# A change to a kernel

A Trainium2 kernel in Tile. Each change is traced through the code before it is run; then its result is given, and at the end why.

## The inputs

From the reference program:

~~~python
D_MODEL = 1024
BATCH = 1
SEQ = 4096
DEPTH = 1
D_MIX = D_MODEL
NORM_EPS = 1e-6
GLA_HEADS = 4
GLA_DK = 64
GLA_DV = 128
GLA_KW = GLA_HEADS * GLA_DK
GLA_VW = GLA_HEADS * GLA_DV
GLA_GATE_RANK = 16
GLA_TAU = 16.0
GLA_CHUNK = 64
RWKV_HEAD = 64
RWKV_W = D_MIX - GLA_VW
RWKV_HEADS = RWKV_W // RWKV_HEAD
RWKV_DECAY_RANK = 64
RWKV_A_RANK = 64
RWKV_GN_EPS = 64e-5
GLA_SPLITS = (GLA_KW, GLA_KW, GLA_VW, GLA_GATE_RANK, GLA_VW)
RWKV_SHIFT_SPLITS = (RWKV_W, RWKV_W, RWKV_W, RWKV_DECAY_RANK, RWKV_A_RANK)
GLA_IN = sum(GLA_SPLITS)
RWKV_SHIFT_W = sum(RWKV_SHIFT_SPLITS)
RWKV_IN = RWKV_SHIFT_W + RWKV_W
IN_WIDTH = GLA_IN + RWKV_IN
kernel_name = "hymba_gla_rwkv7_hybrid"
_drawn_inputs = setup_inputs
def setup_inputs(seed: int = 0) -> dict:
    key = jax.random.key(seed)
    ks = jax.random.split(key, 20)
    n = jax.random.normal
    L = DEPTH
    return {
        "x": n(ks[0], (BATCH, SEQ, D_MODEL), jnp.float32),
        "norm_w": 1.0 + 0.05 * n(ks[1], (L, D_MODEL), jnp.float32),
        "w_in": n(ks[2], (L, D_MODEL, IN_WIDTH), jnp.float32) * D_MODEL ** -0.5,
        "gla_gate_up": n(ks[3], (L, GLA_GATE_RANK, GLA_KW), jnp.float32) * GLA_GATE_RANK ** -0.5,
        "gla_gate_bias": 0.1 * n(ks[4], (L, GLA_KW), jnp.float32),
        "gla_norm_w": 1.0 + 0.05 * n(ks[5], (L, GLA_DV), jnp.float32),
        "rwkv_mu": jax.random.uniform(ks[6], (L, RWKV_SHIFT_W), jnp.float32),
        "rwkv_w0": jax.random.uniform(ks[7], (L, RWKV_W), jnp.float32, -6.0, -1.0),
        "rwkv_w_up": 0.1 * n(ks[8], (L, RWKV_DECAY_RANK, RWKV_W), jnp.float32),
        "rwkv_a0": 0.1 * n(ks[9], (L, RWKV_W), jnp.float32),
        "rwkv_a_up": 0.1 * n(ks[10], (L, RWKV_A_RANK, RWKV_W), jnp.float32),
        "rwkv_k_k": 0.85 + 0.05 * n(ks[11], (L, RWKV_W), jnp.float32),
        "rwkv_k_a": 1.0 + 0.05 * n(ks[12], (L, RWKV_W), jnp.float32),
        "rwkv_r_k": 0.1 * n(ks[13], (L, RWKV_HEADS, RWKV_HEAD), jnp.float32),
        "rwkv_ln_w": 1.0 + 0.05 * n(ks[14], (L, RWKV_W), jnp.float32),
        "rwkv_ln_b": 0.02 * n(ks[15], (L, RWKV_W), jnp.float32),
        "w_out": n(ks[16], (L, D_MIX, D_MODEL), jnp.float32) * D_MIX ** -0.5,
        "final_norm_w": 1.0 + 0.05 * n(ks[17], (D_MODEL,), jnp.float32),
    }
def setup_inputs(seed=0):
    import zlib
    import numpy as np
    out = dict(_drawn_inputs(seed))
    spreads = {}
    factors = {'gla_gate_bias': 3.511,
     'gla_norm_w': 2.685,
     'rwkv_w_up': 4.182,
     'rwkv_a0': 4.006,
     'rwkv_k_k': 3.057,
     'rwkv_k_a': 2.926,
     'rwkv_ln_w': 3.357,
     'rwkv_ln_b': 7.878}
    for name, (base, spread) in spreads.items():
        noise = np.random.default_rng([zlib.crc32(name.encode()), seed]).standard_normal(out[name].shape)
        drawn = base * np.exp(spread * noise) if base else spread * noise
        out[name] = __import__('jax').numpy.asarray(drawn.astype(out[name].dtype))
    for name, factor in factors.items():
        out[name] = (out[name] * factor).astype(out[name].dtype)
    return out
~~~

## The kernel

This version passes the check below.

~~~python
import math
from contextlib import ExitStack
import concourse.bass as bass
import concourse.tile as tile
from concourse import bass_isa, mybir
from concourse.masks import make_identity
from concourse._compat import with_exitstack
F32 = mybir.dt.float32
F16 = mybir.dt.float16
I32 = mybir.dt.int32
U8 = mybir.dt.uint8
AF = mybir.ActivationFunctionType
ALU = mybir.AluOpType
AX = mybir.AxisListType
PSUM = bass.MemoryType.PSUM
DRAM = bass.MemoryType.DRAM
P = 128
DM = 1024
KT = 8
TB = 512
C = 64
NW = {"r": 4, "g": 3, "o": 2}
NSA = 1
NXR = 2
NEWTON = {"a": "a", "g": "a", "c": "c"}
NM = {"g": 5, "r": 5}
STEP = 4
LAG = 2.3
XL = 0.0
PB = {"inr": 1, "ing": 1, "ino": 1, "ch": 1, "y": 1, "ab": 2, "g": 1}
NC = TB // C
DECAY = math.exp(-0.5)
W_WA = 0
W_R, W_RK, W_RV, W_RG = 1, 5, 9, 13
W_Q, W_K, W_V, W_GG = 17, 19, 21, 25
NWT = 29
PK_MU = 0
PK_W0 = 13
PK_A0 = 17
PK_KK = 21
PK_KA = 25
PK_RK = 29
PK_LW = 33
PK_LB = 37
PK_GB = 41
PK_GN = 43
PK_NW = 44
PK_FN = 52
NPK = 60
CK_BONES = 0
CK_GONES = 32
CK_C64 = 64
CK_MC = 128
CK_MG = 256
CK_SM = 384
CK_GM = 896
NCK = 1408
@with_exitstack
def hymba_kernel(ctx, tc, xT, wt, wg, wo, wua, gup, pk, ck, out):
    nc = tc.nc
    nc.scalar.preload_act_table_set("exp_and_others")
    NT = out.shape[1]
    NB = NT // TB
    one = ctx.enter_context(tc.tile_pool(name="one", bufs=1))
    wp = ctx.enter_context(tc.tile_pool(name="wp", bufs=1))
    big = ctx.enter_context(tc.tile_pool(name="big", bufs=1))
    un = ctx.enter_context(tc.tile_pool(name="un", bufs=1))
    rt = ctx.enter_context(tc.tile_pool(name="rt", bufs=1))
    dr = ctx.enter_context(tc.tile_pool(name="dr", bufs=1, space=DRAM))
    psp = ctx.enter_context(tc.tile_pool(name="psp", bufs=1, space=PSUM))
    TABLES = ("pkt", "scl", "invs", "hinv", "mu_s", "omu_s", "carry", "wosc", "woinv", "gnh")
    now = [0.0]
    streams = []
    ready, used, busy = {}, {}, {}
    def parts(ap):
        if ap.tensor.name.rsplit("_", 1)[0] in TABLES:
            return []
        if ap.space == DRAM:
            return [(ap.tensor.name, 0)]
        a = ap.start_partition()
        return [(ap.tensor.name, h) for h in range(a // 64, (a + ap.shape[0] - 1) // 64 + 1)]
    def place(eng, t, d):
        q = busy.setdefault(eng, [])
        while q and q[0][1] < now[0] - 100:
            q.pop(0)
        i = 0
        for i, (a, e) in enumerate(q):
            if t + d <= a:
                break
            t = max(t, e)
        else:
            i = len(q)
        q.insert(i, (t, t + d))
        return t
    def account(eng, out, ins, d, lag):
        rdy = lambda k: (lambda r: r[0] - 0.1 if r[1] == eng and eng in "VSG" else r[0])(ready.get(k, (0.0, "")))
        t = max([0.0] + [rdy(k) for a in ins for k in parts(a)]
                + [used.get(k, 0.0) for k in parts(out)]
                + [rdy(k) for k in parts(out) if eng != "T"])
        if eng == "T":
            t = max(t, now[0])
            now[0] = t + d
        else:
            t = place(eng, t, d)
        for a in ins:
            for k in parts(a):
                used[k] = max(used.get(k, 0.0), t + d + 0.1)
        for k in parts(out):
            ready[k] = (t + d + lag, eng)
    RATE = {"V": (0.07, 1 / 960), "S": (0.2, 1 / 1400), "G": (0.07, 1.6 / 960)}
    class Engine:
        def __init__(self, name, eng):
            self.name, self.eng = name, eng
        def __getattr__(self, op):
            f = getattr(self.eng, op)
            def call(*a, **kw):
                aps = [x for x in list(a) + list(kw.values()) if isinstance(x, bass.AP)]
                if aps:
                    o, ins = aps[0], aps[1:]
                    n = max(math.prod(x.shape) // max(x.shape[0], 1) for x in aps)
                    if self.name == "T":
                        r = ins[-1] if op == "matmul" else ins[0]
                        n = math.prod(r.shape) // r.shape[0] if op == "matmul" else r.shape[0]
                        account("T", o, ins, n * (4 if r.dtype == F32 else 1) / 2400, 0.25)
                    elif self.name == "D":
                        b = math.prod(o.shape) * (2 if o.dtype == F16 else 4)
                        account("D", o, ins, max(0.06, b / 3.6e5), LAG)
                    else:
                        fix, per = RATE[self.name]
                        account(self.name, o, ins, fix + n * per, 0.2)
                return f(*a, **kw)
            return call
    def after(*what):
        t = 0.0
        for x in what:
            if isinstance(x, tuple):
                r = ring.get((x[0], F32))
                for i in range(x[1] if r else 0):
                    y = r[1][(r[0] + i) % len(r[1])]
                    t = max([t] + [used.get(k, 0.0) for k in parts(y)])
            else:
                t = max([t] + [ready.get(k, (0.0, ""))[0] for k in parts(x)])
        return t
    def spawn(gen, prio):
        streams.append([prio, 0.0, None, gen])
    def run():
        while streams:
            can = [s for s in streams if s[2] is None or s[2]()]
            go = [s for s in can if s[1] <= now[0]]
            if not go:
                now[0] = min(s[1] for s in can)
                continue
            s = min(go, key=lambda s: s[0])
            try:
                y = next(s[3])
            except StopIteration:
                streams.remove(s)
                continue
            s[1], s[2] = (now[0], y) if callable(y) else (y, None)
    V, S, G, T, D = (Engine(n, e) for n, e in (("V", nc.vector), ("S", nc.scalar), ("G", nc.gpsimd), ("T", nc.tensor), ("D", nc.sync)))
    ring = {}
    def sb(pool, shape, dt, tag, bufs=1):
        key = (tag, dt)
        if key not in ring:
            ring[key] = [0, [pool.tile(shape, dt, tag=f"{tag}_{i}", name=f"{tag}_{i}") for i in range(bufs)]]
        r = ring[key]
        t = r[1][r[0] % len(r[1])]
        r[0] += 1
        return t
    def tmp():
        return sb(rt, [P, TB], F32, "xr", NXR)
    f4 = lambda t: t.rearrange("p (c t) -> p c t", c=4)
    f3 = lambda t: t.rearrange("p (c t) -> p c t", c=NC)
    xp = [[sb(big, [P, 2, 2, TB], F16, f"x16_{i}_{k}") for k in range(KT // 2)] for i in range(2)]
    x16 = [[x[k // 2][:, k % 2] for k in range(KT)] for x in xp]
    mfree = {k: [sb(big, [P, TB], F32, f"mg{k}{i}") for i in range(n)] for k, n in NM.items()}
    xfirst = (mfree["g"] + mfree["r"])[:KT]
    wot = lambda: sb(wp, [P, 2, KT, P], F16, "wo", NW["o"])
    for k in range(KT):
        D.dma_start(xfirst[k], xT[P * k:P * k + P, 0:TB])
    pkt = sb(one, [P, NPK], F32, "pkt")
    D.dma_start(pkt, pk)
    mc = sb(one, [P, 4, P], U8, "mc")
    mg = sb(one, [P, 4, P], U8, "mg")
    bones = sb(one, [P, 32], F32, "bones")
    gones = sb(one, [P, 32], F32, "gones")
    c64 = sb(one, [P, 64], F32, "c64")
    smask = sb(one, [P, TB], U8, "smask")
    gmask = sb(one, [P, TB], U8, "gmask")
    D.dma_start(bones, ck[:, CK_BONES:CK_BONES + 32])
    D.dma_start(gones, ck[:, CK_GONES:CK_GONES + 32])
    D.dma_start(c64, ck[:, CK_C64:CK_C64 + 64])
    ident = sb(one, [P, P], F32, "ident")
    make_identity(nc, ident)
    wuat = sb(one, [P, 512], F32, "wuat")
    D.dma_start(wuat, wua)
    gupt = sb(one, [P, 256], F32, "gupt")
    G.memset(gupt, 0.0)
    for g in range(4):
        D.dma_start(gupt[32 * g:32 * g + 16, :], gup)
    half_p = sb(one, [P, 12], F32, "half_p")
    V.tensor_scalar_mul(half_p, pkt[:, PK_W0:PK_W0 + 12], 0.5)
    hka = sb(one, [P, 8], F32, "hka")
    V.tensor_scalar_mul(hka[:, 0:4], pkt[:, PK_KA:PK_KA + 4], 0.5)
    V.tensor_scalar(hka[:, 4:8], pkt[:, PK_KA:PK_KA + 4], -0.5, 1.0, ALU.mult, ALU.add)
    omu = sb(one, [P, 13], F32, "omu")
    V.tensor_scalar(omu, pkt[:, PK_MU:PK_MU + 13], -1.0, 1.0, ALU.mult, ALU.add)
    mu_s = sb(one, [P, 13], F32, "mu_s")
    omu_s = sb(one, [P, 13], F32, "omu_s")
    invs = sb(one, [P, 32], F32, "invs")
    hinv = sb(one, [P, 32], F32, "hinv")
    carry = sb(one, [P, 13], F32, "carry")
    V.memset(carry, 0.0)
    gnh = sb(one, [P, 4], F32, "gnh")
    Sst = [sb(one, [P, 64], F32, f"Sst{p}") for p in range(4)]
    Gst = [sb(one, [P, P], F32, f"Gst{j}") for j in range(2)]
    for t in Sst + Gst:
        G.memset(t, 0.0)
    NBUF = 2
    De = [sb(un, [P, NC, P], F32, f"De{i}") for i in range(NBUF)]
    Do = [sb(un, [P, NC, P], F32, f"Do{i}") for i in range(NBUF)]
    Nb = [sb(un, [P, NC, P], F32, f"Nb{i}") for i in range(NBUF)]
    TT = [sb(un, [P, NC, 64], F32, f"TT{i}") for i in range(NBUF)]
    SC = [sb(un, [P, 4, P], F32, f"SC{i}") for i in range(1)]
    for i in range(NBUF):
        G.memset(De[i], 0.0)
        V.memset(Do[i], 0.0)
        G.memset(Nb[i], 0.0)
        V.memset(TT[i], 0.0)
    G.memset(SC[0], 0.0)
    def pow2(mx, s_out, i_out):
        b = sb(rt, [P, 4], F32, "pw", 4)
        V.tensor_scalar_max(b[:, 0:1], mx, 1e-30)
        V.tensor_scalar(b[:, 1:2].bitcast(I32), b[:, 0:1].bitcast(I32), 0x7F800000, None, ALU.bitwise_and)
        V.tensor_scalar(s_out.bitcast(I32), b[:, 1:2].bitcast(I32), -1.0, float(268 << 23), ALU.mult, ALU.add)
        V.tensor_scalar(i_out.bitcast(I32), b[:, 1:2].bitcast(I32), float(-(14 << 23)), None, ALU.add)
    def absmax_scale(src, s_out, i_out):
        m = sb(rt, [P, 2], F32, "am", 4)
        V.tensor_reduce(m[:, 0:1], src, op=ALU.max, axis=AX.XY if len(src.shape) == 3 else AX.X, apply_absolute_value=True)
        G.partition_all_reduce(m[:, 1:2], m[:, 0:1], P, bass_isa.ReduceOp.absmax)
        pow2(m[:, 1:2], s_out, i_out)
    raws = [xp[1][i].rearrange("p k a t -> p (k a t)").bitcast(F32).rearrange("p (k t) -> p k t", k=KT) for i in range(4)]
    hls = [wot(), wot()]
    wdr = [dr.tile([2, P, KT, P], F16, tag=f"wdr{i}", name=f"wdr{i}") for i in range(NWT + KT)]
    wgs = sb(one, [P, 2, KT, 32], F16, "wgs")
    scl = sb(one, [P, 40], F32, "scl")
    wosc = sb(one, [P, KT], F32, "wosc")
    woinv = sb(one, [P, KT], F32, "woinv")
    nwx = sb(one, [P, 10], F32, "nwx")
    split_done = set()
    def split(src, sc, h, l):
        S.activation(h, src, AF.Copy, scale=sc)
        V.scalar_tensor_tensor(l, src, sc, h, ALU.mult, ALU.subtract)
    def get_w(i, st="g"):
        if i not in split_done:
            yield lambda: i in split_done
        if st == "o":
            if done["W"] < NWT + KT:
                yield lambda: done["W"] == NWT + KT
            w = wot()
            w = [w[:, 0], w[:, 1]]
        else:
            w = [sb(wp, [P, KT, P], F16, "w" + st, NW[st]) for _ in range(2)]
        for a in range(2):
            D.dma_start(w[a], wdr[i][a])
        return w
    def load_raw(n, i):
        D.dma_start(raws[n % 4], wt[i] if i < NWT else wo[i - NWT])
    def split_w(n, i):
        raw, hl = raws[n % 4], hls[n % 2]
        if i >= NWT:
            k = i - NWT
            absmax_scale(raw, wosc[:, k:k + 1], woinv[:, k:k + 1])
            split(raw, wosc[:, k:k + 1], hl[:, 0], hl[:, 1])
        else:
            iv = invs[:, i:i + 1]
            absmax_scale(raw, scl[:, i:i + 1], iv)
            split(raw, scl[:, i:i + 1], hl[:, 0], hl[:, 1])
            V.tensor_scalar(iv, iv, nwx[:, 9:10], 0.125 if W_Q <= i < W_K else 1.0, ALU.mult, ALU.mult)
            if W_R <= i < W_RG or i == W_WA:
                j = i - 1 if i else 12
                V.tensor_tensor(mu_s[:, j:j + 1], pkt[:, j:j + 1], iv, ALU.mult)
                V.tensor_tensor(omu_s[:, j:j + 1], omu[:, j:j + 1], iv, ALU.mult)
            elif i >= W_GG or W_RG <= i < W_Q:
                V.tensor_scalar_mul(hinv[:, i:i + 1], iv, 0.5)
                if i >= W_GG:
                    h = i - W_GG
                    V.tensor_tensor(gnh[:, h:h + 1], hinv[:, i:i + 1], pkt[:, PK_GN:PK_GN + 1], ALU.mult)
        D.dma_start(wdr[i].rearrange("a p k t -> p a (k t)"), hl.rearrange("p a k t -> p a (k t)"))
        split_done.add(i)
        done["W"] += 1
    def w_order():
        a = [W_WA] + [w + p for p in range(4) for w in (W_RK, W_R, W_RV, W_RG)]
        g = [x for j in range(2) for x in (W_K + j, W_Q + j, W_V + 2 * j, W_V + 2 * j + 1, W_GG + 2 * j, W_GG + 2 * j + 1)]
        o = []
        while a or g:
            o += a[:3] + g[:2]
            a, g = a[3:], g[2:]
        return o + [NWT + n for n in range(KT)]
    def newton(src, mul, add, mx, st):
        v = sb(rt, [P, P], F32, "nv" + NEWTON[st])
        y = sb(rt, [P, P], F32, "ny" + st)
        t = sb(rt, [P, P], F32, "nt" + NEWTON[st])
        if mx is not None:
            V.tensor_scalar_max(v, src, mx)
        else:
            V.tensor_scalar(v, src, mul, add, ALU.mult, ALU.add)
        V.tensor_scalar(t.bitcast(I32), v.bitcast(I32), 1, None, ALU.logical_shift_right)
        V.tensor_scalar(y.bitcast(I32), t.bitcast(I32), -1.0, float(0x5F1FFFF9), ALU.mult, ALU.add)
        for a, c in ((-0.703952253, 1.681913948), (-0.5, 1.5000003)):
            V.tensor_tensor(t, y, y, ALU.mult)
            V.scalar_tensor_tensor(t, t, a, v, ALU.mult, ALU.mult)
            V.scalar_tensor_tensor(y, t, c, y, ALU.add, ALU.mult)
        return y
    def stat_mm(ps, ones, src):
        for g in range(4):
            T.matmul(ps[32 * g:32 * g + 32, 0:P], lhsT=ones, rhs=src[:, P * g:P * g + P], start=True, stop=True)
    def bcast(rows, heads, o, st):
        d = sb(dr, [heads, 4, P], F32, "bcd" + st, 2)
        if heads == 2:
            D.dma_start(d.rearrange("h g t -> g h t"), rows[0:P:16])
        else:
            D.dma_start(d[0], rows[0:P:32])
        n = P // heads
        D.dma_start(o, d.rearrange("h g t -> h (g t)").unsqueeze(1).broadcast_to((heads, n, TB)))
    def pbank(tag):
        return sb(psp, [P, TB], F32, tag, PB[tag])
    def x_block(b):
        acc = sb(rt, [P, TB], F32, "xacc")
        for k in range(KT):
            xr = sb(rt, [P, TB], F32, "xr", NXR)
            if b > 0:
                D.dma_start(xr, xT[P * k:P * k + P, TB * b:TB * b + TB])
            x = xr if b > 0 else xfirst[k]
            if k == 0:
                S.activation(acc, x, AF.Square)
            else:
                S.activation(xr, x, AF.Square)
                (G if b > 0 else V).tensor_tensor(acc, acc, xr, ALU.add)
        yield after(acc, ("ino", 1))
        ps = pbank("ino")
        stat_mm(ps, gones, acc)
        y = newton(ps[:, 0:P], 1.0 / DM, 1e-6, None, "g")
        rb = sb(rt, [P, TB], F32, "xacc")
        bcast(y, 1, rb, "x")
        xs = x16[b % 2]
        for k in range(KT):
            if b > 0:
                t = sb(rt, [P, TB], F32, "xr", NXR)
                D.dma_start(t, xT[P * k:P * k + P, TB * b:TB * b + TB])
            else:
                t = xfirst[k]
            V.scalar_tensor_tensor(t, t, nwx[:, k:k + 1], rb, ALU.mult, ALU.mult)
            S.copy(xs[k][:, 0, :], t)
            V.tensor_tensor(xs[k][:, 1, :], t, xs[k][:, 0, :], ALU.subtract)
        done["X0"] += 1
        yield now[0]
    def proj(w, xs, st="g"):
        yield after(w[0], xs[STEP - 1], ("in" + st, 1))
        ps = pbank("in" + st)
        for n, (a, c) in enumerate(((0, 0), (0, 1), (1, 0))):
            for k in range(KT):
                if k % STEP == 0 and n + k > 0:
                    yield after(w[a], xs[k + STEP - 1])
                T.matmul(ps, lhsT=w[a][:, k, :], rhs=xs[k][:, c, :], start=(n == 0 and k == 0), stop=(n == 2 and k == KT - 1))
        return ps
    def shift(ps, j, o):
        a = sb(rt, [P, TB + 1], F32, "sa", NSA)
        S.copy(a[:, 0:1], carry[:, j:j + 1])
        S.activation(a[:, 1:TB + 1], ps, AF.Copy, scale=mu_s[:, j:j + 1])
        V.scalar_tensor_tensor(o, ps, omu_s[:, j:j + 1], a[:, 0:TB], ALU.mult, ALU.add)
        S.copy(carry[:, j:j + 1], a[:, TB:TB + 1])
        return o
    lo, hi = slice(0, 64), slice(64, 128)
    def rwkv_ab(u, p, b, xs, WA):
        de, do, nb, tt = De[u % NBUF], Do[u % NBUF], Nb[u % NBUF], TT[u % NBUF]
        cs_ = slice(P * p, P * p + P)
        tA = lambda tag, n=1: sb(rt, [P, TB], F32, tag, n)
        rk = shift((yield from proj((yield from get_w(W_RK + p, "r")), xs, "r")), 4 + p, tA("rk"))
        rn = tA("rn")
        S.activation(rn, rk, AF.Square, scale=pkt[:, PK_KK + p:PK_KK + p + 1])
        yield after(("ab", 1))
        pz = pbank("ab")
        T.matmul(pz, lhsT=wuat[0:64, cs_], rhs=WA[0:64, :], start=True, stop=True)
        E = tA("E")
        S.activation(E, pz, AF.Tanh, scale=0.5, bias=half_p[:, p:p + 1])
        G.tensor_scalar(E, E, 0.5, 0.5, ALU.mult, ALU.add)
        V.tensor_tensor_scan(E, smask, E, 0.0, ALU.mult, ALU.add)
        EP = sb(rt, [P, NC, C + 1], F32, "EP", 1)
        G.memset(EP[:, :, 0:1], 1.0)
        S.activation(EP[:, :, 1:C + 1], f3(E), AF.Exp, scale=-DECAY)
        S.activation(E, E, AF.Exp, scale=DECAY)
        EM = f3(E)
        PC = sb(rt, [P, NC, 1], F32, "PC", 3)
        V.tensor_copy(PC, EP[:, :, C:C + 1])
        yield after(("ab", 1))
        pa = pbank("ab")
        T.matmul(pa, lhsT=wuat[64:128, cs_], rhs=WA[64:128, :], start=True, stop=True)
        ta = tA("ta")
        S.activation(ta, pa, AF.Tanh, scale=0.5, bias=half_p[:, 4 + p:5 + p])
        kf = tA("kf")
        G.tensor_scalar(kf, ta, hka[:, p:p + 1], hka[:, 4 + p:5 + p], ALU.mult, ALU.add)
        V.tensor_tensor(kf, kf, rk, ALU.mult)
        yield after(rn, ("ab", 1))
        pst = pbank("ab")
        stat_mm(pst, bones, rn)
        bcast(newton(pst[:, 0:P], None, None, 1e-24, "a"), 2, rn, "a")
        V.scalar_tensor_tensor(rn, rk, pkt[:, PK_KK + p:PK_KK + p + 1], rn, ALU.mult, ALU.mult)
        V.scalar_tensor_tensor(ta, ta, 1.0, rn, ALU.add, ALU.mult)
        r = shift((yield from proj((yield from get_w(W_R + p, "r")), xs, "r")), p, tA("r"))
        bk = sb(un, [P, NC, P], F32, "bk", 2)
        yield lambda: done["C"] >= u - 1
        for q_, d_ in ((lo, de), (hi, do)):
            V.tensor_tensor(d_[q_, :, 64:128], f3(r)[q_], EP[q_, :, 1:C + 1], ALU.mult)
        for q_, ob, ok in ((lo, lo, hi), (hi, hi, lo)):
            V.tensor_tensor(bk[q_, :, ok], f3(kf)[q_], EM[q_], ALU.mult)
        V.scalar_tensor_tensor(r, r, pkt[:, PK_RK + p:PK_RK + p + 1], kf, ALU.mult, ALU.mult)
        for q_, d_ in ((lo, de), (hi, do)):
            V.tensor_tensor(d_[q_, :, 0:64], f3(rn)[q_], EP[q_, :, 0:C], ALU.mult)
        for q_, ob, ok in ((lo, lo, hi), (hi, hi, lo)):
            V.scalar_tensor_tensor(bk[q_, :, ob], f3(ta)[q_], -0.5, EM[q_], ALU.mult, ALU.mult)
        v = shift((yield from proj((yield from get_w(W_RV + p, "r")), xs, "r")), 8 + p, tA("v"))
        yield after(r, ("ab", 1))
        pst = pbank("ab")
        stat_mm(pst, bones, r)
        brow = sb(rt, [P, P], F32, "brow", 1)
        S.copy(brow, pst[:, 0:P])
        bv = tA("bv", 2)
        bcast(brow, 2, bv, "b")
        V.tensor_tensor(bv, bv, v, ALU.mult)
        yield after(bk, de, do, ("ab", 2))
        for c0 in range(0, NC, 4):
            pe = f4(pbank("ab"))
            po = f4(pbank("ab"))
            for i in range(4):
                T.matmul(pe[:, i, :], lhsT=bk[0:64, c0 + i, :], rhs=de[0:64, c0 + i, :], start=True, stop=True)
                T.matmul(po[:, i, :], lhsT=bk[64:128, c0 + i, :], rhs=do[64:128, c0 + i, :], start=True, stop=True)
            cc = slice(c0, c0 + 4)
            V.copy_predicated(nb[0:64, cc, :], mc[0:64], pe[0:64])
            V.copy_predicated(nb[64:128, cc, :], mc[64:128], po[64:128])
            V.copy_predicated(de[64:128, cc, :], mc[64:128], pe[64:128])
            V.copy_predicated(do[0:64, cc, :], mc[0:64], po[0:64])
            yield after(("ab", 2))
        F = sb(rt, [P, 1024], F32, "f4", 1).rearrange("p (k t) -> p k t", k=32)
        nd = sb(dr, [4, NC, 32, 32], F32, "nd", 2)
        for q in range(4):
            h = 32 * (q % 2)
            D.dma_start(nd[q].rearrange("c j i -> j c i"), nb[32 * q:32 * q + 32, :, h:h + 32])
        D.dma_start(F, nd.rearrange("q c j i -> (q c) (j i)").unsqueeze(0).broadcast_to((4, 32, 1024)))
        Tc = sb(rt, [P, 8, 32], F32, "Tc", 1)
        tm = sb(rt, [P, 8, 32], F32, "tm", 1)
        G.memset(Tc, 0.0)
        for g in range(4):
            G.memset(Tc[32 * g:32 * g + 32].rearrange("p m i -> p (m i)")[:, g:256:36], 1.0)
        for j in range(31):
            m, w = j // 4 + 1, 31 - j
            G.tensor_tensor(tm[:, :m, :w], Tc[:, :m, j:j + 1].broadcast_to((P, m, w)),
                            F[:, j:j + 1, j + 1:].broadcast_to((P, m, w)), ALU.mult)
            G.tensor_tensor(Tc[:, :m, j + 1:], Tc[:, :m, j + 1:], tm[:, :m, :w], ALU.add)
        td = sb(dr, [8, 4, 32, 32], F32, "td", 2)
        for g in range(4):
            D.dma_start(td[:, g].rearrange("m q i -> q m i"), Tc[32 * g:32 * g + 32])
        for q in range(4):
            h = 32 * (q % 2)
            D.dma_start(tt[32 * q:32 * q + 32, :, h:h + 32],
                              td[:, :, NC * q:NC * q + NC].rearrange("m g c i -> (m g) c i"))
        for c0 in range(0, NC, 4):
            yield after(("ab", 1))
            pt = f4(pbank("ab"))
            for i in range(4):
                T.transpose(pt[:, i, :], bk[:, c0 + i, :], ident)
            S.copy(bk[:, c0:c0 + 4, :], pt)
        yield after(v, ("ab", 1))
        sv = sb(un, [P, NC, 2, 64], F32, "sv", 2)
        pv = pbank("ab").rearrange("p (c t) -> p c t", c=NC)
        for c in range(NC):
            t_ = slice(C * c, C * c + C)
            T.matmul(pv[64:128, c, :], lhsT=v[0:64, t_], rhs=c64[0:64, :], start=True, stop=True)
            T.matmul(pv[0:64, c, :], lhsT=v[64:128, t_], rhs=c64[64:128, :], start=True, stop=True)
        S.copy(sv[64:128, :, 0, :], pv[64:128])
        S.copy(sv[0:64, :, 1, :], pv[0:64])
        i = W_RG + p
        pg = yield from proj((yield from get_w(i, "r")), xs, "r")
        tg = tA("rgs", 2)
        S.activation(tg, pg, AF.Tanh, scale=hinv[:, i:i + 1])
        V.scalar_tensor_tensor(tg, tg, 1.0, pg, ALU.add, ALU.mult)
        units[u] = (de, do, nb, tt, sv, bk, PC, bv, tg)
        done["A"] += 1
    def rwkv_c(p, b, mgt, st_):
        de, do, nb, tt, sv, bkt, PC, bv, tg = st_
        Ta = sb(rt, [P, NC, 32], F32, "Ta", 1)
        Vs = sb(rt, [P, NC, 32], F32, "Vs", 1)
        yield after(tt, nb)
        for q0 in (0, 64):
            V.transpose(Ta[q0:q0 + 32], tt[q0:q0 + 32, :, 0:32])
        yield after(Ta, ("y", 1))
        pl = pbank("y").rearrange("p (a c t) -> p a c t", a=2, c=NC)
        for c in range(NC):
            for q0 in (0, 64):
                T.matmul(pl[q0 + 32:q0 + 64, 0, c, :], lhsT=nb[q0:q0 + 32, c, 32:64], rhs=Ta[q0:q0 + 32, c, :],
                         start=True, stop=True)
        for q0 in (0, 64):
            V.tensor_copy(Vs[q0 + 32:q0 + 64], pl[q0 + 32:q0 + 64, 0])
        yield after(Vs)
        for c in range(NC):
            for q0 in (0, 64):
                T.matmul(pl[q0:q0 + 32, 1, c, :], lhsT=Vs[q0 + 32:q0 + 64, c, :], rhs=tt[q0 + 32:q0 + 64, c, 32:64],
                         start=True, stop=True)
        for q0 in (0, 64):
            S.copy(tt[q0:q0 + 32, :, 32:64], pl[q0:q0 + 32, 1])
        yield after(tt, bkt, sv, ("y", 1))
        py = pbank("y").rearrange("p (c t) -> p c t", c=NC)
        st = Sst[p]
        S.copy(sv[0:64, 0, 0, :], st[0:64])
        V.tensor_copy(sv[64:128, 0, 1, :], st[64:128])
        dd = ((lo, de, 0), (hi, do, 1))
        for c in range(NC):
            pc = pbank("ch").rearrange("p (a t) -> p a t", a=8)
            for q_, d_, e in dd:
                T.matmul(pc[q_, 0, :], lhsT=d_[:, c, 0:64], rhs=sv[:, c, e, :], start=True, stop=True)
            us = sb(rt, [P, 64], F32, "us", 2)
            S.copy(us, pc[:, 0, :])
            for q_, d_, e in dd:
                T.matmul(py[q_, c, :], lhsT=sv[:, c, e, :], rhs=d_[:, c, 64:128], start=True, stop=False)
            psd = sb(rt, [P, 64], F32, "psd", 2)
            for q_, d_, e in dd:
                S.activation(psd[q_], sv[q_, c, e, :], AF.Copy, scale=PC[q_, c])
            yield after(us) + XL
            for q_, d_, e in dd:
                T.matmul(pc[q_, 1, :], lhsT=tt[q_, c, :], rhs=us[q_], start=True, stop=True)
            S.copy(sv[lo, c, 0, :], pc[lo, 1, :])
            S.copy(sv[hi, c, 1, :], pc[hi, 1, :])
            yield after(sv) + XL
            for q_, d_, e in dd:
                T.matmul(pc[q_, 2, :], lhsT=bkt[:, c, q_], rhs=sv[:, c, e, :], start=True, stop=True)
            for q_, d_, e in dd:
                T.matmul(py[q_, c, :], lhsT=sv[q_, c, e, :], rhs=nb[q_, c, 64:128], start=False, stop=True)
            for q_, d_, e in dd:
                dst = sv[q_, c + 1, e, :] if c < NC - 1 else st[q_]
                V.scalar_tensor_tensor(dst, pc[q_, 2, :], PC[q_, c], psd[q_], ALU.mult, ALU.add)
            yield after(sv, ("ch", 1)) + XL
        y = sb(rt, [P, TB], F32, "cy")
        rs = sb(rt, [P, TB], F32, "crs")
        S.copy(y, py.rearrange("p c t -> p (c t)"))
        S.activation(rs, y, AF.Square)
        yield after(rs, ("ch", 1))
        pst = pbank("ch")
        stat_mm(pst, bones, rs)
        bcast(newton(pst[:, 0:P], 1.0 / 64, 64e-5, None, "c"), 2, rs, "c")
        V.tensor_tensor(y, y, rs, ALU.mult)
        V.scalar_tensor_tensor(y, y, pkt[:, PK_LW + p:PK_LW + p + 1], bv, ALU.mult, ALU.add)
        i = W_RG + p
        G.tensor_scalar(y, y, pkt[:, PK_LB + p:PK_LB + p + 1], hinv[:, i:i + 1], ALU.add, ALU.mult)
        yield lambda: len(mfree["r"]) > 0
        mgt[4 + p] = mfree["r"].pop(0)
        V.tensor_tensor(mgt[4 + p], y, tg, ALU.mult)
        absmax(mgt, 4 + p)
        done["C"] += 1
    def gla_lr(xs):
        yield after(wgs, xs[KT - 1], ("g", 1))
        pr = pbank("g")
        for n, (a, c) in enumerate(((0, 0), (0, 1), (1, 0))):
            for k in range(2):
                for g in range(4):
                    T.matmul(pr[32 * g:32 * g + 32, :], lhsT=wgs[:, a, 2 * g + k, :], rhs=xs[2 * g + k][:, c, :],
                             start=(n == 0 and k == 0), stop=(n == 2 and k == 1))
                yield now[0]
        glr = sb(rt, [P, TB], F32, "glr")
        S.activation(glr, pr, AF.Copy, scale=invs[:, NWT:NWT + 1])
        return glr
    gla = {}
    def gla_proj(j, b, xs):
        n = 2 * b + j
        tG = lambda tag, n=1: sb(rt, [P, TB], F32, tag, n)
        g = gla[n] = {}
        i = W_K + j
        pkk = yield from proj((yield from get_w(i)), xs)
        yield lambda: done["GE"] > n
        ki = g["ki"] = f4(tG("ki"))
        V.scalar_tensor_tensor(ki, f4(pkk), invs[:, i:i + 1], g["bc"], ALU.mult, ALU.mult)
        i = W_Q + j
        pq = yield from proj((yield from get_w(i)), xs)
        qi = g["qi"] = f4(tG("qi"))
        V.scalar_tensor_tensor(qi, f4(pq), invs[:, i:i + 1], g["ep"], ALU.mult, ALU.mult)
        vt = g["vt"] = sb(un, [P, 4, 2 * P], F32, "vt", 1)
        for m in range(2):
            i = W_V + 2 * j + m
            w = yield from get_w(i)
            yield after(w[0], w[1], ("ing", 1))
            ps = f4(pbank("ing"))
            for t in range(4):
                for m_, (a, c) in enumerate(((0, 0), (0, 1), (1, 0))):
                    for k in range(KT):
                        T.matmul(ps[:, t, :], lhsT=xs[k][:, c, P * t:P * t + P], rhs=w[a][:, k, :],
                                 start=(m_ == 0 and k == 0), stop=(m_ == 2 and k == KT - 1))
                    if t < 3 or m_ < 2:
                        yield now[0]
            S.activation(vt[:, :, P * m:P * m + P], ps, AF.Copy, scale=invs[:, i:i + 1])
        done["GV"] += 1
        for e in range(2):
            i = W_GG + 2 * j + e
            pg = yield from proj((yield from get_w(i)), xs)
            yield lambda: done["GH"] >= 2 * n + e - 1
            tg = g[e] = tG("gg", 2)
            S.activation(tg, pg, AF.Tanh, scale=hinv[:, i:i + 1])
            V.scalar_tensor_tensor(tg, tg, 1.0, pg, ALU.add, ALU.mult)
            done["GG"] += 1
    def gla_pair(j, b, mgt, glr):
        n = 2 * b + j
        tG = lambda tag, n=1: sb(rt, [P, TB], F32, tag, n)
        gb = pkt[:, PK_GB + j:PK_GB + j + 1]
        yield after(glr, ("g", 1))
        pz = pbank("g")
        T.matmul(pz, lhsT=gupt[:, P * j:P * j + P], rhs=glr, start=True, stop=True)
        bc, ep = tG("gbc"), tG("gep")
        V.tensor_scalar(bc, pz, gb, 0.0, ALU.add, ALU.min)
        S.activation(ep, pz, AF.Abs, bias=gb)
        S.activation(ep, ep, AF.Exp, scale=-1.0)
        S.activation(ep, ep, AF.Ln, bias=1.0)
        G.tensor_tensor(bc, bc, ep, ALU.subtract)
        V.tensor_tensor_scan(bc, gmask, bc, 0.0, ALU.mult, ALU.add)
        bc, ep = f4(bc), f4(ep)
        nm = sb(rt, [P, 4, 4], F32, "nm", 2)
        mid = bc[:, :, 63:64].rearrange("p c o -> p (c o)")
        G.tensor_scalar(nm[:, 0], mid, -1.0 / 16, None, ALU.mult)
        G.tensor_scalar(nm[:, 1], mid, 1.0 / 16, None, ALU.mult)
        S.activation(nm[:, 2], mid, AF.Exp, scale=1.0 / 16)
        for c in range(4):
            S.activation(ep[:, c], bc[:, c], AF.Exp, scale=1.0 / 16, bias=nm[:, 0, c:c + 1])
            S.activation(bc[:, c], bc[:, c], AF.Exp, scale=-1.0 / 16, bias=nm[:, 1, c:c + 1])
        V.tensor_copy(nm[:, 3], ep[:, :, P - 1:P].rearrange("p c o -> p (c o)"))
        V.tensor_tensor(nm[:, 2, 1:4], nm[:, 2, 1:4], nm[:, 3, 0:3], ALU.mult)
        yield lambda: n in gla
        g = gla[n]
        g["bc"], g["ep"] = bc, ep
        done["GE"] += 1
        yield lambda: done["GV"] > n
        ki, qi, vt = g["ki"], g["qi"], g["vt"]
        kt, sm = bc, ep
        yield after(ki, ("g", 1))
        pt = f4(pbank("g"))
        for c in range(4):
            T.transpose(pt[:, c, :], ki[:, c, :], ident)
        S.copy(kt, pt)
        yield after(kt, vt, ("g", 1))
        pd = f4(pbank("g"))
        for c in range(4):
            for e in range(2):
                q_ = slice(64 * e, 64 * e + 64)
                T.matmul(pd[q_, c, :], lhsT=kt[:, c, q_], rhs=vt[:, c, P * e:P * e + P], start=True, stop=True)
        gs = Gst[j]
        t = gs
        for c in range(4):
            S.activation(sm[:, c], t, AF.Copy, scale=nm[:, 2, c:c + 1])
            o = sb(rt, [P, P], F32, "gt", 2)
            V.scalar_tensor_tensor(o, t, nm[:, 2, c:c + 1], pd[:, c, :], ALU.mult, ALU.add)
            t = o
        S.activation(gs, t, AF.Copy, scale=nm[:, 3, 3:4])
        for e in range(2):
            h = 2 * j + e
            q_ = slice(64 * e, 64 * e + 64)
            yield after(qi, ki, ("g", 1))
            sc = SC[0]
            pp = f4(pbank("g"))
            for c in range(4):
                T.matmul(pp[:, c, :], lhsT=ki[q_, c, :], rhs=qi[q_, c, :], start=True, stop=True)
            V.copy_predicated(sc, mg, pp)
            yield after(sc, sm, vt, ("g", 1))
            po = f4(pbank("g"))
            for c in range(4):
                T.matmul(po[:, c, :], lhsT=vt[:, c, P * e:P * e + P], rhs=sc[:, c, :], start=True, stop=False)
                T.matmul(po[:, c, :], lhsT=sm[q_, c, :], rhs=qi[q_, c, :], start=False, stop=True)
            o, rs = tG("go"), tG("grs")
            S.copy(o, po.rearrange("p c t -> p (c t)"))
            S.activation(rs, o, AF.Square)
            yield after(rs, ("g", 1))
            pst = pbank("g")
            stat_mm(pst, gones, rs)
            bcast(newton(pst[:, 0:P], 1.0 / P, 1e-6, None, "g"), 1, rs, "g")
            V.scalar_tensor_tensor(o, o, gnh[:, h:h + 1], rs, ALU.mult, ALU.mult)
            yield lambda: len(mfree["g"]) > 0 and done["GG"] > 2 * n + e
            mgt[h] = mfree["g"].pop(0)
            V.tensor_tensor(mgt[h], o, g[e], ALU.mult)
            absmax(mgt, h)
            done["GH"] += 1
        gla.pop(n)
    def absmax(mgt, k):
        V.tensor_reduce(mgt[KT][:, k:k + 1], mgt[k], op=ALU.max, axis=AX.X, apply_absolute_value=True)
    def out_block(b, mgt):
        am = sb(rt, [P, 4], F32, "oam", 2)
        absmax_scale(mgt[KT], am[:, 0:1], am[:, 1:2])
        mh = x16[b % 2]
        for k in range(KT):
            S.activation(mh[k][:, 0, :], mgt[k], AF.Copy, scale=am[:, 0:1])
            V.scalar_tensor_tensor(mh[k][:, 1, :], mgt[k], am[:, 0:1], mh[k][:, 0, :], ALU.mult, ALU.subtract)
        acc = sb(rt, [P, TB], F32, "xacc")
        for n in range(KT):
            w = yield from get_w(NWT + n, "o")
            ps = yield from proj(w, mh, "o")
            iv = sb(rt, [P, 1], F32, "iv", 4)
            V.tensor_tensor(iv, am[:, 1:2], woinv[:, n:n + 1], ALU.mult)
            xr = sb(rt, [P, TB], F32, "xr", NXR)
            D.dma_start(xr, xT[P * n:P * n + P, TB * b:TB * b + TB])
            V.scalar_tensor_tensor(mgt[n], ps, iv, xr, ALU.mult, ALU.add)
            if n == 0:
                S.activation(acc, mgt[n], AF.Square)
            else:
                S.activation(xr, mgt[n], AF.Square)
                G.tensor_tensor(acc, acc, xr, ALU.add)
        yield after(acc, ("ino", 1))
        pst = pbank("ino")
        stat_mm(pst, gones, acc)
        rs = sb(rt, [P, TB], F32, "xacc")
        bcast(newton(pst[:, 0:P], 1.0 / DM, 1e-6, None, "g"), 1, rs, "g")
        for n in range(KT):
            V.scalar_tensor_tensor(mgt[n], mgt[n], pkt[:, PK_FN + n:PK_FN + n + 1], rs, ALU.mult, ALU.mult)
            D.dma_start(out[P * n:P * n + P, TB * b:TB * b + TB], mgt[n])
            mfree["g" if n < 4 else "r"].append(mgt[n])
        yield now[0]
    done = dict.fromkeys(("A", "C", "G", "GE", "GV", "GG", "GH", "O", "X", "X0", "W"), 0)
    absmax_scale(pkt[:, PK_NW:PK_NW + KT], nwx[:, 8:9], nwx[:, 9:10])
    V.tensor_scalar(nwx[:, 0:KT], pkt[:, PK_NW:PK_NW + KT], nwx[:, 8:9], 1.0 / 32, ALU.mult, ALU.mult)
    V.tensor_scalar_mul(nwx[:, 9:10], nwx[:, 9:10], 32.0)
    raw = sb(rt, [P, 1024], F32, "f4", 1).rearrange("p (k t) -> p k t", k=KT)[:, :, 0:16]
    D.dma_start(raw, wg)
    iv = invs[:, NWT:NWT + 1]
    absmax_scale(raw, scl[:, NWT:NWT + 1], iv)
    V.tensor_tensor(iv, iv, nwx[:, 9:10], ALU.mult)
    G.memset(wgs, 0.0)
    split(raw, scl[:, NWT:NWT + 1], wgs[:, 0, :, 0:16], wgs[:, 1, :, 0:16])
    units = {}
    mgts = [[None] * KT + [sb(one, [P, KT], F32, f"mxs{b % 3}")] for b in range(NB)]
    def masks():
        for m_, o_ in ((smask, CK_SM), (gmask, CK_GM)):
            mt = tmp()
            D.dma_start(mt, ck[:, o_:o_ + TB])
            V.tensor_copy(m_, mt)
        mtmp = tmp().rearrange("p (a i) -> p a i", a=4)[:, 0:2]
        D.dma_start(mtmp, ck[:, CK_MC:CK_MC + 256].rearrange("p (m i) -> p m i", m=2))
        for i in range(4):
            V.tensor_copy(mc[:, i, :], mtmp[:, 0, :])
            V.tensor_copy(mg[:, i, :], mtmp[:, 1, :])
    def stream_w():
        o = w_order()
        for n in range(4):
            load_raw(n, o[n])
        yield lambda: done["X0"] > 0
        masks()
        for n, i in enumerate(o):
            split_w(n, i)
            if n + 4 < len(o):
                load_raw(n + 4, o[n + 4])
            yield after(hls[n % 2])
    def stream_x():
        for b in range(NB):
            yield lambda: done["O"] >= b - 1 and (b == 0 or done["A"] > 4 * b - 4 and done["W"] == NWT + KT)
            yield from x_block(b)
            done["X"] += 1
    def stream_a():
        for b in range(NB):
            yield lambda: done["X"] > b
            xs = x16[b % 2]
            WA = shift((yield from proj((yield from get_w(W_WA, "r")), xs, "r")), 12, sb(rt, [P, TB], F32, "wa"))
            S.activation(WA[0:64, :], WA[0:64, :], AF.Tanh)
            for p in range(4):
                yield from rwkv_ab(4 * b + p, p, b, xs, WA)
    def stream_c():
        for u in range(4 * NB):
            yield lambda: done["A"] > u
            yield from rwkv_c(u % 4, u // 4, mgts[u // 4], units.pop(u))
    def stream_p():
        for b in range(NB):
            yield lambda: done["X"] > b
            for j in range(2):
                yield lambda: done["GH"] >= 4 * b + 2 * j
                yield from gla_proj(j, b, x16[b % 2])
    def stream_g():
        for b in range(NB):
            yield lambda: done["X"] > b
            glr = yield from gla_lr(x16[b % 2])
            for j in range(2):
                yield from gla_pair(j, b, mgts[b], glr)
            done["G"] += 1
    def stream_o():
        for b in range(NB):
            yield lambda: done["C"] >= 4 * b + 4 and done["G"] > b and done["X"] >= min(b + 2, NB)
            yield from out_block(b, mgts[b])
            done["O"] += 1
    with tc.manual_schedule(engines={mybir.EngineType.PE}):
        for prio, gen in enumerate((stream_c(), stream_g(), stream_a(), stream_x(), stream_o(), stream_p(), stream_w())):
            spawn(gen, prio)
        run()
def _layout(d):
    import numpy as np
    f = lambda n: np.asarray(d[n])[0]
    x = np.asarray(d["x"])[0]
    w = f("w_in")
    RW = 1552
    cols = [np.r_[RW + 1536:RW + 1664]]
    for o in (RW, RW + 512, RW + 1024, RW + 1664):
        cols += [np.arange(o + P * p, o + P * p + P) for p in range(4)]
    for o, n in ((0, 2), (256, 2), (512, 4), (1040, 4)):
        cols += [np.arange(o + P * p, o + P * p + P) for p in range(n)]
    kp = lambda a: np.ascontiguousarray(a.reshape(KT, P, a.shape[1]).transpose(1, 0, 2))
    wt = np.stack([kp(w[:, c]) for c in cols])
    wg = kp(w[:, 1024:1040])
    wo = np.stack([kp(f("w_out")[:, P * n:P * n + P]) for n in range(KT)])
    wua = np.concatenate([f("rwkv_w_up"), f("rwkv_a_up")], 0)
    col = lambda a: np.asarray(a).reshape(-1, P).T
    mu = f("rwkv_mu")
    pk = np.concatenate([col(mu[:1536]), col(mu[1536:]), col(f("rwkv_w0")), col(f("rwkv_a0")), col(f("rwkv_k_k")),
                         col(f("rwkv_k_a")), col(f("rwkv_r_k")), col(f("rwkv_ln_w")), col(f("rwkv_ln_b")),
                         col(f("gla_gate_bias")), col(f("gla_norm_w")), col(f("norm_w")),
                         col(d["final_norm_w"])], 1)
    i = np.arange(P)
    ck = np.zeros((P, NCK), np.float32)
    ck[:64, CK_BONES] = 1
    ck[64:, CK_BONES + 16] = 1
    ck[:, CK_GONES] = 1
    ck[:, CK_C64:CK_C64 + 64] = np.tile(np.eye(64) - 1.0 / 64, (2, 1))
    j, t = i[:, None] % 64, np.arange(64)[None]
    ck[:, CK_MC:CK_MC + 64] = t > j
    ck[:, CK_MC + 64:CK_MC + 128] = t >= j
    ck[:, CK_MG:CK_MG + 128] = i[None] >= i[:, None]
    ck[:, CK_SM:CK_SM + TB] = np.arange(TB) % C != 0
    ck[:, CK_GM:CK_GM + TB] = np.arange(TB) % P != 0
    return {"xT": x.T, "wt": wt, "wg": wg, "wo": wo, "wua": wua, "gup": f("gla_gate_up"), "pk": pk, "ck": ck}
def kernel(**inputs):
    import numpy as _np
    import concourse.bacc as _bacc
    import concourse.tile as _tile
    from concourse import mybir as _mybir
    from concourse.bass_utils import run_bass_kernel_spmd as _run
    nc = _bacc.Bacc("TRN2", target_bir_lowering=False, num_devices=1)
    arrays, args = {}, []
    for name, a in _layout(inputs).items():
        a = _np.ascontiguousarray(a)
        arrays[f"in_{name}_dram"] = a
        args.append(nc.dram_tensor(f"in_{name}_dram", a.shape, _mybir.dt.from_np(a.dtype), kind="ExternalInput").ap())
    nt = inputs["x"].shape[1]
    args.append(nc.dram_tensor("out_0_dram", (DM, nt), F32, kind="ExternalOutput").ap())
    with _tile.TileContext(nc, schedule_with_timeline_sim=True) as tc:
        hymba_kernel(tc, *args)
    r = _run(nc, [arrays], core_ids=[0])
    got = r.results[0]["out_0_dram"]
    return _np.ascontiguousarray(got.T)[None]
~~~

## The check

Each version is built for the chip and then run in the instruction-level simulator with its race detector on. The run must end, and the outputs must be finite and agree with the reference within bounds. A version can fail by a data race, a semaphore race, a deadlock, NaN or inf, wrong values, a read of memory that it has not written, or a refusal by the build. The simulator fills memory that was never written with NaN and refuses most reads of bytes that still belong to an earlier tile. Tile gives a tile its slot at its first write; tiles of one tag take their slots in the order in which the code first writes them, while other ready work may be reordered; a deadlock over slots is found when the kernel is built.

## Change 1, to the kernel above

~~~diff
--- before.py
+++ after.py
@@ -27,6 +27,7 @@
 STEP = 4
 LAG = 2.3
 XL = 0.0
+PACE = 6.0
 PB = {"inr": 1, "ing": 1, "ino": 1, "ch": 1, "y": 1, "ab": 2, "g": 1}
 NC = TB // C
 DECAY = math.exp(-0.5)
@@ -312,9 +313,9 @@
             V.scalar_tensor_tensor(t, t, a, v, ALU.mult, ALU.mult)
             V.scalar_tensor_tensor(y, t, c, y, ALU.add, ALU.mult)
         return y
-    def stat_mm(ps, ones, src):
+    def stat_mm(ps, ones, src, first=True, last=True):
         for g in range(4):
-            T.matmul(ps[32 * g:32 * g + 32, 0:P], lhsT=ones, rhs=src[:, P * g:P * g + P], start=True, stop=True)
+            T.matmul(ps[32 * g:32 * g + 32, 0:P], lhsT=ones, rhs=src[:, P * g:P * g + P], start=first, stop=last)
     def bcast(rows, heads, o, st):
         d = sb(dr, [heads, 4, P], F32, "bcd" + st, 2)
         if heads == 2:
@@ -327,19 +328,25 @@
         return sb(psp, [P, TB], F32, tag, PB[tag])
     def x_block(b):
         acc = sb(rt, [P, TB], F32, "xacc")
+        if b == 0:
+            ps = pbank("ino")
         for k in range(KT):
             xr = sb(rt, [P, TB], F32, "xr", NXR)
             if b > 0:
                 D.dma_start(xr, xT[P * k:P * k + P, TB * b:TB * b + TB])
             x = xr if b > 0 else xfirst[k]
-            if k == 0:
+            if b == 0:
+                S.activation(xr, x, AF.Square)
+                stat_mm(ps, gones, xr, k == 0, k == KT - 1)
+            elif k == 0:
                 S.activation(acc, x, AF.Square)
             else:
                 S.activation(xr, x, AF.Square)
-                (G if b > 0 else V).tensor_tensor(acc, acc, xr, ALU.add)
-        yield after(acc, ("ino", 1))
-        ps = pbank("ino")
-        stat_mm(ps, gones, acc)
+                G.tensor_tensor(acc, acc, xr, ALU.add)
+        if b > 0:
+            yield after(acc, ("ino", 1))
+            ps = pbank("ino")
+            stat_mm(ps, gones, acc)
         y = newton(ps[:, 0:P], 1.0 / DM, 1e-6, None, "g")
         rb = sb(rt, [P, TB], F32, "xacc")
         bcast(y, 1, rb, "x")
@@ -750,7 +757,7 @@
             split_w(n, i)
             if n + 4 < len(o):
                 load_raw(n + 4, o[n + 4])
-            yield after(hls[n % 2])
+            yield max(after(hls[n % 2]), PACE * n)
     def stream_x():
         for b in range(NB):
             yield lambda: done["O"] >= b - 1 and (b == 0 or done["A"] > 4 * b - 4 and done["W"] == NWT + KT)
~~~

### Trace

1. The hunks, in order.
 - A constant `PACE = 6.0` is added.
 - `stat_mm` gains `first` and `last`, passed as `start` and `stop` to four matmuls on `ps[32g:32g+32, 0:P]`.
 - In `x_block`, for b == 0, `ps = pbank("ino")` is taken at the start. Each k squares `xfirst[k]` into `xr` (ring of 2) and feeds it to `stat_mm`. `acc` ("xacc") is not written, and the yield before the stats is gone. For b > 0 the old path stays, with the add on `G`.
 - `stream_w` yields `max(after(hls[n % 2]), PACE * n)`.

2. Accumulation flags. At k=0 the four matmuls have start=True, one per 32-partition quadrant. For k=1..6 both flags are False, and k=7 has stop=True. Can the k=0 start of g=1 clear the bits of g=0? `gones` is [P,32], so M=32 and each output lies in exactly one quadrant. The Trainium skill's "PSUM — Partial Sum Buffer" limits the clearing to the bank times the quadrants written, and calls groups in different quadrants of one bank independent. Each quadrant therefore sees one start and seven adds. The clearing question closes on the quadrant bounds.

3. Value. The old form summed squares over k and then multiplied by ones. The new form multiplies each square by ones and sums in PSUM, which is the same sum of 1024 squares in fp32. `newton(ps[:, 0:P], 1.0 / DM, ...)` reads columns 0..127, all of them written. Only rounding differs.

4. The `xr` ring. k=0 writes xr_0, k=1 writes xr_1, k=2 writes xr_0 again while the k=0 matmuls may still be reading it. These are tracked tiles, so the ScalarE write at k=2 depends on the four matmuls of k=0, and the k=7 write depends on k=5. Those matmuls come earlier in PE order, and those of k=0 need only `gones` and xr_0, both produced without any PE work. No cycle forms. `xr` is fp32 in SBUF, [P,128] per slice, a legal moving operand.

5. `acc` at b=0. Is "xacc" read unwritten? No line reads `acc` at b=0. `rb` is the same tile, and `bcast` writes all of it by DMA (heads=1, n=128, 512 columns) before `V.scalar_tensor_tensor(t, t, nwx..., rb, ...)`. At b=1 `S.activation(acc, x, AF.Square)` writes first at k=0. Closed.

6. Bank "ino". Between `pbank("ino")` and the last b=0 matmul there is no yield, so no other stream can enter. `out_block(0)` needs `done["X"] >= 2`. At b=1 the start matmul into the same tile is ordered after the reads by `newton`. The first PE instructions are now these 32, preceded by nothing on PE.

7. Emission order after the lost yield. Streams g, a, c block first, then x runs to `yield now[0]` with X0=1. Formerly `stream_w` issued its four `load_raw` during x's wait; now it does so afterwards. The loads write `xp[1]`, whereas block 0 writes `xp[0]`, so no data order depends on it. Could `gmask` be read before `masks()` is emitted? After X=1, stream g yields `after(wgs, xs[KT-1], ("g", 1))`. The estimate for xs[7] lies beyond `now`, since newton, the broadcast and eight V/S rounds follow the last matmul. Streams a and p stop on `i in split_done`. `stream_w` is then the only one ready, issues its loads, finds X0 > 0 and emits `masks()`. `gmask`, `mg` and `smask` are written before their readers.

8. Pacing. Trips: n=0 yields at least 0, n=13 at least 78, n=36 at least 216 µs on the model clock. `now[0] = min(s[1] for s in can)` jumps to such times, so this wait always ends. Consumers of `wdr` wait on `split_done`. `x_block(1)`, which overwrites the raw buffers, waits for `done["W"] == NWT + KT`, and `get_w(..., "o")` does too, protecting `hls`. Slower splitting only delays these.

9. One table read lacks a direct guard: `gnh[:, h:h+1]` in `gla_pair` stands before the wait on `done["GG"]`. Its writer is `split_w` of `W_GG + h`. Order from `w_order()`: V1 is n=9, GG0 n=13, GG1 n=14; V3 is n=24, GG2 n=27, GG3 n=28. The read comes after `done["GV"] > n`. Can pacing push the gnh write past it?
 - For j=1, the paced gap from V3 to GG2 is 3 trips, 18 µs. From V3's split the modelled path is about 5 µs of split, a 1.5 µs store plus lag 2.3, a 1.5 µs load plus 2.3, and about 5 µs of matmuls, some 17 µs. Transposes, `pd`, scores, `po`, copy, square and their yields add about 10. The read is emitted near 27 µs, after GG2.
 - For j=0 the gap is 4 trips, at most 24 µs if pacing binds. DMA traffic near 4.4 µs per weight after a start near 25 µs puts trip 9 near 65, above 54, so the natural rate binds there and the gap is nearer 18. The read again falls later, though the margin is a few µs.
 - For e=1, the e=0 wait needs the projection from GG0, some 14 µs after its split, beyond the next trip. Closed.

10. Rings crossing streams under changed timing. PC has 3 slots, and unit u writes one with `done["C"] >= u - 2` already met. `sv`, `bv` and `rgs` with 2 slots are written after `done["C"] >= u - 1`. "xacc" is shared by x and o, but `done["O"] >= b - 1` and `done["X"] >= min(b + 2, NB)` exclude overlap. `ki`, `qi`, `vt` are gated by GH. All are counts, independent of pace.

11. Weighing. The PSUM accumulation is sound by quadrants, the buffers are tracked, and no wait can close a loop. The riskiest item is the `gnh` read whose emission relies on modelled time. The estimate places it after its writer, with modest margin; a failure there would be a read of unwritten memory. For the new PSUM access the closing line is `start=first` with 32-row outputs. A pass is forecast.

Verdict before the run: it passes the check (chance of passing: 83 in 100).

### Result

The version read memory that it had not written, or went out of bounds.

~~~text
RuntimeError: Attempt to read data for sbuf tensor gnh_0_140 (id: 43) accessed memory that's uninitialized
~~~

## Trying a fix

Step 9 found this fault: tensor `gnh_0_140` (id 43) is `gnh`, read before the `done["GG"]` wait. Its modelled margin fails under the `PACE * n` yield. `GG > 2 * n + e` implies that head's `split_w` was emitted, so the wait must precede the read.

~~~diff
--- before.py
+++ after.py
@@ -685,6 +685,6 @@
             stat_mm(pst, gones, rs)
             bcast(newton(pst[:, 0:P], 1.0 / P, 1e-6, None, "g"), 1, rs, "g")
+            yield lambda: len(mfree["g"]) > 0 and done["GG"] > 2 * n + e
             V.scalar_tensor_tensor(o, o, gnh[:, h:h + 1], rs, ALU.mult, ALU.mult)
-            yield lambda: len(mfree["g"]) > 0 and done["GG"] > 2 * n + e
             mgt[h] = mfree["g"].pop(0)
             V.tensor_tensor(mgt[h], o, g[e], ALU.mult)
~~~

`done["GG"]` grows only after `get_w(W_GG + h)` has seen `split_done`, which `split_w` sets after emitting the `gnh` write. The read is thus emitted later whatever the pace. The wait existed one line below, so no new dependency between streams arises, and no tile is added. `hinv`, `invs`, `mu_s` and `woinv` are already read behind `get_w` or a count. What remains is a hidden second fault from the shifted emission order. Chance of passing: 88 in 100.

The patched version passed the check.

The run confirms that the swap cures the fault, with pacing and PSUM accumulation kept; the patched version was not run on a chip. It gives up emitting the multiply ahead of the gate's projection and a free `mfree["g"]` tile, a little more than the split alone requires. The `gmask` scan in `gla_pair` still rests on step 7's estimate: a wait for `done["W"] > 0` before it would mend that (not run). The try's list of guarded tables has one exception: `invs[:, NWT:NWT + 1]`, which `gla_lr` reads, stands behind no `get_w` and only behind the count `done["X"] > b`, which does not track its write, but it is written above `run()`, so program order puts the write first.

## Why change 1 failed

Dependencies follow emission order, so a writer emitted later cannot hold back an earlier reader; the code and the message show it. Before the change only timing protected these lines: the unpaced `yield after(hls[n % 2])` kept the splits ahead. No run separates the pacing from the moved statistics; that the pacing used up the margin is read from the code. `done["GV"] > n` covers the value weights, not the gate's.

A chip would be harmed too: both instructions sit on VectorE in the wrong program order, so a head would be scaled by leftover bytes (not run).

The trace in hindsight. Step 9 found the very read, said it "lacks a direct guard", and then closed it on estimates: "The read is emitted near 27 µs, after GG2". Its positions 9, 13, 24 and 27 are right. The inference is not, because a modelled margin of a few microseconds is no ordering.

It also left out priority. `stream_w()` is last in the `enumerate` tuple, and `run()` picks `min(go, key=lambda s: s[0])`, so a split whose time has come still yields to every other ready stream, the g stream included. `PACE * n` is only a lower bound on the time of split n+1.

Step 11 repeated the error by forecasting a pass from that margin. In step 7 the order of `gmask` rests on the same kind of estimate, though no run contradicted it; `smask` and `mg` are read behind waits that a split must have met.

To carry over. When a change shifts the timing of a stream in a scheduler that emits by modelled time, find for each table column the counter, set or fixed place in the program that forces its write to be emitted before its first read. An estimated margin does not close the question.
